# A change to a kernel

A Trainium2 kernel in raw Bass. Each change is traced through the code before it is run; then its result is given, and at the end why.

## The inputs

From the reference program:

~~~python
D_MODEL = 1024
BATCH = 1
SEQ = 256
DEPTH = 1
DEC_BATCH = 1
DEC_SEQ = 1024
PAST_LEN = 128
D_MIX = D_MODEL
POOL_WIDTH = D_MIX // 2
POOL_WINDOWS = (2, 4, 8, 16)
POOL_GROUP = POOL_WIDTH // len(POOL_WINDOWS)
MLSTM_WIDTH = D_MIX - POOL_WIDTH
MLSTM_HEADS = 4
MLSTM_HEAD_DIM = MLSTM_WIDTH // MLSTM_HEADS
CHUNK = 128
N_GATE_COLS = 4 * MLSTM_HEADS
OFF_POOL = 0
OFF_Q = OFF_POOL + POOL_WIDTH
OFF_K = OFF_Q + MLSTM_WIDTH
OFF_V = OFF_K + MLSTM_WIDTH
OFF_O = OFF_V + MLSTM_WIDTH
OFF_G = OFF_O + MLSTM_WIDTH
P_IN = OFF_G + N_GATE_COLS
N_GROUPS = 4
EXPERTS_PER_GROUP = 8
N_EXPERTS = N_GROUPS * EXPERTS_PER_GROUP
TOP_K_INNER = 2
D_EXPERT = D_MODEL // 2
MOE_BLOCK = 128
EPS = 1e-6
kernel_name = "hymba_pool_mlstm_hmoe_encoder"
_drawn_inputs = setup_inputs
def setup_inputs(seed: int = 0) -> dict:
    key = jax.random.key(seed)
    ks = jax.random.split(key, 20)
    f32 = jnp.float32
    nrm = lambda k, shape, s: jax.random.normal(k, shape, f32) * s
    H = MLSTM_HEADS
    i_bias = nrm(ks[6], (DEPTH, 2 * H), 0.1)
    f_bias = jnp.tile(jnp.linspace(3.0, 6.0, H, dtype=f32), 2)[None, :] + nrm(ks[7], (DEPTH, 2 * H), 0.1)
    return {
        "x_prompt": nrm(ks[0], (BATCH, SEQ, D_MODEL), 1.0),
        "x_sample": nrm(ks[1], (DEC_BATCH, DEC_SEQ, D_MODEL), 1.0),
        "norm1_g": 1.0 + nrm(ks[2], (DEPTH, D_MODEL), 0.05),
        "w_in": nrm(ks[3], (DEPTH, D_MODEL, P_IN), D_MODEL ** -0.5),
        "pool_w": nrm(ks[4], (DEPTH, len(POOL_WINDOWS), POOL_GROUP, POOL_GROUP), POOL_GROUP ** -0.5),
        "pool_scale": 1.0 + nrm(ks[5], (DEPTH, POOL_WIDTH), 0.1),
        "gate_b": jnp.concatenate([i_bias, f_bias], axis=-1),
        "head_norm_g": 1.0 + nrm(ks[8], (DEPTH, MLSTM_WIDTH), 0.05),
        "w_out": nrm(ks[9], (DEPTH, D_MIX, D_MODEL), D_MIX ** -0.5),
        "norm2_g": 1.0 + nrm(ks[10], (DEPTH, D_MODEL), 0.05),
        "router_group_w": nrm(ks[11], (DEPTH, D_MODEL, N_GROUPS), D_MODEL ** -0.5),
        "router_group_b": nrm(ks[12], (DEPTH, N_GROUPS), 0.01),
        "router_expert_w": nrm(ks[13], (DEPTH, D_MODEL, N_GROUPS, EXPERTS_PER_GROUP), D_MODEL ** -0.5),
        "router_expert_b": nrm(ks[14], (DEPTH, N_GROUPS, EXPERTS_PER_GROUP), 0.01),
        "expert_w_gate": nrm(ks[15], (DEPTH, N_EXPERTS, D_MODEL, D_EXPERT), D_MODEL ** -0.5),
        "expert_w_up": nrm(ks[16], (DEPTH, N_EXPERTS, D_MODEL, D_EXPERT), D_MODEL ** -0.5),
        "expert_w_down": nrm(ks[17], (DEPTH, N_EXPERTS, D_EXPERT, D_MODEL), D_EXPERT ** -0.5),
        "final_norm_g": 1.0 + nrm(ks[18], (D_MODEL,), 0.05),
    }
def setup_inputs(seed=0):
    import zlib
    import numpy as np
    out = dict(_drawn_inputs(seed))
    spreads = {}
    factors = {'router_group_b': 3.399, 'router_expert_b': 3.554}
    for name, (base, spread) in spreads.items():
        noise = np.random.default_rng([zlib.crc32(name.encode()), seed]).standard_normal(out[name].shape)
        drawn = base * np.exp(spread * noise) if base else spread * noise
        out[name] = __import__('jax').numpy.asarray(drawn.astype(out[name].dtype))
    for name, factor in factors.items():
        out[name] = (out[name] * factor).astype(out[name].dtype)
    return out
~~~

## The kernel

This version passes the check below. Parts that the changes do not touch are left out, as marked.

~~~python
from contextlib import ExitStack
import numpy as np
import concourse.bass as bass
from concourse import mybir
F32 = mybir.dt.float32
F32R = mybir.dt.float32r
BF16 = mybir.dt.bfloat16
I32 = mybir.dt.int32
ALU = mybir.AluOpType
ACT = mybir.ActivationFunctionType
AX = mybir.AxisListType
P = 128
KB = 1024
EPS = 1e-6
MASKED = -1e30
def build(nc, x_prompt, x_sample, norm1_g, w_in, pool_w, pool_scale, gate_b, head_norm_g, w_out,
# ... lines 17 to 20 left out
    T = S0 + S1
    NT = T // P
# ... lines 23 to 28 left out
    GR = router_group_w.shape[2]
    EPG = router_expert_w.shape[3]
    E = GR * EPG
    F = expert_w_gate.shape[3]
    KF = F // P
    NL = GR + E
    CAP = T
    SEGS = [(0, 512), (512, 512), (1024, 256)]
# ... lines 37 to 43 stand in the diff
    ogate_dram = nc.dram_tensor("ogateT", (MW, T), F32).ap()
    rows_dram = nc.dram_tensor("gate_rows", (NT, H // 2, 4, 2, P), F32).ap()
    units_dram = nc.dram_tensor("mlstm_units", (NT, H // 2, P, 5, 2, P), F32).ap()
    def tokens(t, a, b):
        return (a[0, t * P:(t + 1) * P, :] if t < C0 else b[0, (t - C0) * P:(t - C0 + 1) * P, :])
    base = (nc.sbuf_base + 63) // 64 * 64
    top = [base]
    def at(name, off, shape, dt):
        return nc.alloc_sbuf_tensor_at(name, shape, dt, offset=off)
# ... lines 53 to 57 left out
    ident = const("ident", [P, P])
# ... lines 59 to 64 left out
    first_row = const("first_row", [P, 1], I32)
# ... lines 66 to 73 left out
    ramp_i = const("ramp_i", [P, EPG + E], I32)
    ramp = const("ramp", [P, EPG])
    ebase = const("ebase", [P, E])
# ... lines 77 to 87 left out
    ROWS = top[0]
    inter_rows = const("inter_rows", [P, T])
    negm_rows = const("negm_rows", [P, T])
    mixf = at("mixf", ROWS, [P, 2, KD, P], F32)
    rt = at("rt", ROWS + 8 * KB, [P, 512], F32)
    sentinel = at("sentinel", ROWS, [80, E * CAP // 80], I32)
    slot_ramp_i = at("slot_ramp_i", ROWS + 8 * KB, [P, P + 1], I32)
# ... lines 95 to 98 left out
    wts = const("wts", [P, 4, NT])
    chosen = const("chosen", [P, NT, E], BF16)
# ... lines 101 to 103 left out
    xT_hi = at("xT_hi", X0, [P, KD, T], F32R)
    xT_lo = at("xT_lo", X0 + 40 * KB, [P, KD, T], F32R)
    W0 = X0 + 80 * KB
    w_hi = at("w_hi", W0, [P, 4, KD, P], F32R)
    w_lo = at("w_lo", W0 + 16 * KB, [P, 4, KD, P], F32R)
    w_st = at("w_st", W0 + 32 * KB, [P, 2, KD, P], F32)
    Q0 = W0 + 40 * KB
    qT = at("qT", Q0, [P, H, T], F32)
    kT = at("kT", Q0 + 20 * KB, [P, H, T], F32)
    v = at("v", Q0 + 40 * KB, [P, NT, H, P + 1], F32)
# ... lines 114 to 120 left out
    xn = at("xn", A0 + 12 * KB, [P, 2, D], F32)
    g1_b = at("g1_b", A0 + 20 * KB, [P, D], F32)
    junk = at("junk", A0 + 24 * KB, [P, D], F32)
    g_i, g_f, g_e, g_b, g_m = (at(n, A0 + 5 * KB * i, [64, T], F32)
                               for i, n in enumerate(("g_i", "g_f", "g_e", "g_b", "g_m")))
    V0 = Q0 + 40 * KB + 4 * NT * H * (P + 1)
    ev = at("ev", V0, [P, 4, 512], F32)
    END = V0 + 8 * KB
    assert END <= nc.sbuf_usable_end, (END, nc.sbuf_usable_end, R0)
    h_fb = at("h_fb", X0, [P, 2, NT, MW], F32)
    wo_hi = at("wo_hi", X0 + 40 * KB, [P, KD, D], F32R)
    state = at("state", X0 + 72 * KB, [P, 2, H, P + 1], F32)
    dn = at("dn", X0 + 77 * KB, [P, 2, H], F32)
    rdn = at("rdn", X0 + 77 * KB + 64, [P, 2, H], F32)
    wo_lo = at("wo_lo", W0, [P, KD, D], F32R)
    W_ST = W0 + 32 * KB
    ROWS2 = ROWS + 5 * KB
    WGT_F, QI_F, WGT_B, QI_B, KEY_B = range(5)
    stages = [[(at(f"stage{i}", off, [P, 5, 2, P], F32), 0, 5)] for i, off in enumerate((V0, ROWS, ROWS2, W_ST))]
    stages.append([(at("stage4a", V0 + 5 * KB, [P, 3, 2, P], F32), 0, 3), (at("stage4b", W_ST + 5 * KB, [P, 2, 2, P], F32), 3, 5)])
# ... lines 141 to 144 left out
    first_units = at("first_units", X0 + 40 * KB, [P, KD, T], F32)
    units = [at(f"units{i}", Q0 + 6 * KB * i if i < 3 else V0, [P, H // 2, 6, P], F32) for i in range(4)]
# ... lines 147 to 158 left out
    mix_lo = [at("mix_lo0", W_ST + 4 * KB, [P, KD, P], F32R), cbuf("mix_lo1", [P, KD, P], F32R)]
# ... lines 160 to 162 left out
    x1 = at("x1", END - 4 * NT * D, [P, NT, D], F32)
    g2_b = at("g2_b", X0 + 72 * KB, [P, D], F32)
    og = at("og", X0 + 20 * KB, [P, 2, H, P], F32)
    sq_c = at("sq_c", X0 + 36 * KB, [P, D], F32)
# ... lines 167 to 172 left out
    NST, NRG = 12, 6
    gx = mbuf("gx", [P, 2, D])
    yo = mbuf("yo", [P, 2, D])
    sg = mbuf("sg", [P, F])
    hh = mbuf("hh", [P, F])
    e_st = mbuf("e_st", [P, NST, 2, 512])
    e_hi = mbuf("e_hi", [P, NRG, 2, 512], F32R)
    e_lo = mbuf("e_lo", [P, NRG, 2, 512], F32R)
    ex_hi = mbuf("ex_hi", [P, 2, KD, P], F32R)
    ex_lo = mbuf("ex_lo", [P, 2, KD, P], F32R)
    ht_hi = mbuf("ht_hi", [P, 2, KF, P], F32R)
    ht_lo = mbuf("ht_lo", [P, 2, KF, P], F32R)
    rows_to = mbuf("rows_to", [P, NT * E + 1], I32)
# ... lines 186 to 201 stand in the diff
        return psum[:, i:i + 2, :]
    ctx = ExitStack()
    with ctx:
        ctx.enter_context(nc.allow_non_contiguous_dma(reason="one word to a partition"))
        def sem(name):
            return ctx.enter_context(nc.semaphore(name))
        consts_in, norms_in, table_set, rw_done = sem("consts_in"), sem("norms_in"), sem("table_set"), sem("rw_done")
        x_load = [sem(f"x_load{i}") for i in range(3)]
        w_load = [sem(f"w_load{i}") for i in range(2)]
        ev_out = [sem(f"ev_out{i}") for i in range(4)]
        gbias_in = sem("gbias_in")
        small_done, first_load = sem("small_done"), sem("first_load")
        pool_step, consts_done, bias_zero, edges_done, gate_slot_zero = (
            sem(n) for n in ("pool_step", "consts_done", "bias_zero", "edges_done", "gate_slot_zero"))
        sq_done, root_done, xn_done, xt_ready, xhi_done, xlo_done = (
            sem(n) for n in ("sq_done", "root_done", "xn_done", "xt_ready", "xhi_done", "xlo_done"))
        pads_zero, whi_done, wlo_done, proj_ready, act_took, gates_took, v_took = (
            sem(n) for n in ("pads_zero", "whi_done", "wlo_done", "proj_ready", "act_took", "gates_took", "v_took"))
        pooled, mixer_ready, ev_full = sem("pooled"), sem("mixer_ready"), sem("ev_full")
        g_abs, g_exp, g_ln, rows_ready, turned, dec_ready, cols_done, v_ones, inter_done, rows_out = (
            sem(n) for n in ("g_abs", "g_exp", "g_ln", "rows_ready", "turned", "dec_ready", "cols_done", "v_ones",
                             "inter_done", "rows_out"))
        blk_in = [sem(f"blk_in{i}") for i in range(5)]
# ... lines 225 to 231 stand in the diff
        wohi_done, wolo_done = sem("wohi_done"), sem("wolo_done")
        c_in = [sem(f"c_in{i}") for i in range(2)]
        xc_in = [sem(f"xc_in{i}") for i in range(2)]
        hsum_done, hss_done, hroot_done, hrecip_done, hn_done, hT_ready, mixf_done, mixhi_done, mixlo_done = (
            sem(n) for n in ("hsum_done", "hss_done", "hroot_done", "hrecip_done", "hn_done", "hT_ready", "mixf_done",
                             "mixhi_done", "mixlo_done"))
        out_ready, x1_done, x1root_done, xn2_done, x1T_ready, x1T_done, logits_ready, logits_taken = (
            sem(n) for n in ("out_ready", "x1_done", "x1root_done", "xn2_done", "x1T_ready", "x1T_done", "logits_ready",
                             "logits_taken"))
        xn2_out = [sem(f"xn2_out{i}") for i in range(2)]
        list_out = [sem(f"list_out{i}") for i in range(2)]
        chosen_done, rank_ready, slots_done, totals_ready, totals_read, wexp_done = (
            sem(n) for n in ("chosen_done", "rank_ready", "slots_done", "totals_ready", "totals_read", "wexp_done"))
        e_load = [sem(f"e_load{i}") for i in range(NST)]
        first_rows, later_rows = sem("first_rows"), sem("later_rows")
        gx_load = [sem(f"gx_load{i}") for i in range(2)]
        ehi_done, elo_done, piece_used, no_row, gx_zero, ext_ready, exhi_done, exlo_done = (
            sem(n) for n in ("ehi_done", "elo_done", "piece_used", "no_row", "gx_zero",
                             "ext_ready", "exhi_done", "exlo_done"))
        sg_done, h_ready, ht_ready, hthi_done, htlo_done, y_left, y_right, row_picked, row_placed = (
            sem(n) for n in ("sg_done", "h_ready", "ht_ready", "hthi_done", "htlo_done", "y_left", "y_right",
# ... lines 253 to 260 stand in the diff
        U, G, U_LAST, O, K, Q, VV = 0, NG - 1, NG, NG + 1, NG + 1 + H, NG + 1 + 2 * H, NG + 1 + 3 * H
        NSL = VV + H
        COL = {U: 0, U_LAST: (NG - 1) * P, Q: PW, K: PW + MW, VV: PW + 2 * MW, O: PW + 3 * MW}
        GATES = PW + 4 * MW
        N_EDGE = sum(w - 1 for w in WINDOWS)
        N_CONST = 7
# ... lines 267 to 348 left out
        def slot_loads(i, b):
            return 8 * i + 16 - 8 * b
# ... lines 351 to 357 left out
        def gu_piece(i, c):
            if isinstance(i, int) and i == 0:
                return c, c, c % NRG, 1
            return 12 * i - 4 + c, (8 + c) % NST, (2 + c) % NRG, i + c // 4
        def down_piece(i, c):
            return 12 * i + 4 + c, 4 + c, (4 + c) % NRG, i + 1
        def last_piece(i, c):
            return 12 * i + 8 + c, 8 + c, (2 + c) % NRG, i + 1
        @block.sync
        def _(sp):
# ... lines 368 to 405 left out
            for m in range(G + 1, NSL - 2):
                slice_in(m)
                for kind, after, ready, rows in ((0, K + 1, rows_ready, negm_rows), (1, Q + 2, inter_done, inter_rows)):
                    if m == after:
                        sp.wait_ge(ready, 1)
                        for d in range(2):
                            for pair in range(H // 2):
                                r = 32 * d + 2 * pair
                                sp.dma_start(rows_dram[:, pair, 2 * d + kind, :, :].rearrange("c h n -> h c n"),
                                             rows[r:r + 2, :].rearrange("h (c n) -> h c n", n=P)).then_inc(rows_out, 16)
            def block_in(i):
# ... lines 417 to 427 left out
                rows = rows_dram[ck, pair, :, :, :]
# ... lines 429 to 470 left out
            def x_again(i):
# ... lines 472 to 474 left out
                sp.dma_start(x1[:, t, :], tokens(t, x_prompt, x_sample)).then_inc(xc_in[i % 2], 16)
# ... lines 476 to 519 left out
            def piece_in(piece, src, d2):
                number, slot, _, _ = piece
                wait(sp, elo_done, number - NST + 1)
                dst = e_st[:, slot, :, :]
                sp.dma_start(dst if d2 else dst.rearrange("p a n -> p (a n)"), src).then_inc(e_load[slot], 16)
            def gu_in(i, c):
                w = expert_w_up if c % 2 else expert_w_gate
                kk = 2 * (c // 2)
                piece_in(gu_piece(i, c), w[0, bass.ds(expert_at(i), 1), :, :]
                         .rearrange("a (p k) n -> p (a k) n", k=KD)[:, kk:kk + 2, :], True)
            def down_in(piece, e, c):
                piece_in(piece, expert_w_down[0, bass.ds(expert_at(e), 1), :, :]
# ... lines 532 to 538 left out
            for i in range(2):
                sp.wait_ge(xn2_out[i], 32 * (NT // 2))
# ... lines 541 to 547 left out
            blocks = list_dram.rearrange("(r p e) a -> p r (e a)", p=P, e=E)
            sp.dma_start(rows_to[:, 0:E], blocks[:, 0, :]).then_inc(first_rows, 16)
            for c in range(4):
                gu_in(1, c)
            sp.dma_start(rows_to[:, E:NT * E].rearrange("p (r e) -> p r e", e=E),
# ... lines 553 to 561 left out
            n_half = load_half_steps(sp)
            with sp.Fori(2, n_half) as j:
                step(2 * j)
                step(2 * j + 1)
            last = 2 * n_half - 1
            for c in range(4):
                down_in(last_piece(last, c), last, c)
            sp.dma_start(gf_b[:, :], final_norm_g.rearrange("(a d) -> a d", a=1).broadcast_to([P, D])).then_inc(norms_in, 16)
# ... lines 570 to 583 stand in the diff
                sp.wait_ge(f_done, t + 1)
                sp.dma_start(tokens(t, y_prompt, y_sample), x1[:, t, :]).then_inc(f_out, 16)
            sp.wait_ge(f_out, 16 * NT)
        @block.gpsimd
        def _(pool):
            def x_in_tile(t):
# ... lines 590 to 594 left out
            pool.memset(ident[:, :], 0.0).then_inc(pool_step, 1)
            pool.wait_ge(pool_step, 1)
            pool.affine_select(out=ident[:, :], in_=ident[:, :], compare_op=ALU.not_equal, fill=1.0, base=0,
# ... lines 598 to 606 left out
            for tile, value in ((laterb[:, :], 1.0), (edge[:, :, :], 1.0)):
                pool.memset(tile, value).then_inc(pool_step, 1)
            pool.wait_ge(pool_step, 3)
# ... lines 610 to 616 left out
            pool.iota(rowval[:, :, :], pattern=[[T, 2], [P, NT]], base=0, channel_multiplier=1).then_inc(consts_done, 1)
            pool.iota(sentinel[:, :], pattern=[[0, E * CAP // 80 // P], [1, P]], base=2 * T,
                      channel_multiplier=0).then_inc(pool_step, 1)
            pool.iota(ramp_i[:, 0:EPG], pattern=[[-1, EPG]], base=EPG, channel_multiplier=0).then_inc(pool_step, 1)
            pool.iota(ramp_i[:, EPG:EPG + E].rearrange("p (g e) -> p g e", g=GR), pattern=[[1, GR], [GR, EPG]], base=0,
                      channel_multiplier=0).then_inc(pool_step, 1)
            pool.wait_ge(pool_step, 6)
            pool.tensor_copy(ramp[:, :], ramp_i[:, 0:EPG]).then_inc(consts_done, 1)
            pool.tensor_copy(ebase[:, :], ramp_i[:, EPG:EPG + E]).then_inc(consts_done, 1)
            pool.iota(slot_ramp_i[:, 0:P], pattern=[[E, P]], base=0, channel_multiplier=0).then_inc(pool_step, 1)
            pool.iota(slot_ramp_i[:, P:P + 1], pattern=[[0, 1]], base=0, channel_multiplier=1).then_inc(pool_step, 1)
            pool.wait_ge(pool_step, 8)
            pool.tensor_copy(slot_ramp[:, :], slot_ramp_i[:, 0:P]).then_inc(pool_step, 1)
            pool.memset(token_parts[:, :, 3], 1.0).then_inc(pool_step, 1)
            for i in range(NT):
                pool.tensor_copy(token_parts[:, i, 0:1], slot_ramp_i[:, P:P + 1])
                pool.memset(token_parts[:, i, 1:2], float(order[i])).then_inc(pool_step, 1)
            for part, size in enumerate((float(T), -float(T))):
                pool.memset(turn_sizes[:, part:part + 1], size).then_inc(pool_step, 1)
            for part, size in enumerate((1.0, float(P), 0.0, -2.0 * T)):
                pool.memset(part_sizes[:, part:part + 1], size).then_inc(pool_step, 1)
            pool.wait_ge(pool_step, 26)
            pool.dma_start(list_dram.rearrange("(q n) a -> q (n a)", q=80), sentinel[:, :]).then_inc(table_set, 16)
# ... lines 640 to 644 left out
            pool.wait_ge(table_set, 16)
# ... lines 646 to 652 left out
            def entries_out(i):
                pool.wait_ge(slots_done, 2 * i + 2)
                for k in range(2):
                    pool.indirect_dma_start(
                        out=list_dram, out_offset=bass.IndirectOffsetOnAxis(ap=slot_i[:, i, k:k + 1], axis=0),
                        in_=entry[:, order[i], k:k + 1], in_offset=None).then_inc(list_out[i % 2], 16)
            for i, t in enumerate(order):
# ... lines 660 to 663 left out
                for copy in range(2):
                    pool.dma_start(xn2_dram[copy * T + t * P:copy * T + (t + 1) * P, :],
                                   xn2[:, i % 2, :]).then_inc(xn2_out[i % 2], 16)
                if i >= 1:
                    entries_out(i - 1)
            for i in range(2):
                pool.wait_ge(xn2_out[i], 32 * (NT // 2))
            def rows_in(i, b):
                wait(pool, ext_ready, 2 * i - 2)
# ... lines 673 to 680 stand in the diff
                    rows = row_of[:, b:b + 1]
                pool.indirect_dma_start(
                    out=gx[:, b, :], out_offset=None, in_=xn2_dram,
                    in_offset=bass.IndirectOffsetOnAxis(ap=rows, axis=0),
                    bounds_check=2 * T - 1, oob_is_err=False).then_inc(gx_load[b], 16)
            def rows_out(i, b):
                pool.wait_ge(y_left, i + 1)
                pool.wait_ge(y_right, i + 1)
                pool.tensor_copy(row_to[:, b:b + 1], rows_to[:, bass.ds(i, 1)]).then_inc(row_placed, 1)
                pool.wait_ge(row_placed, i + 1)
                pool.sem_inc(pool_past, 1)
# ... lines 692 to 743 stand in the diff
        def _(pe):
            def product3(out, a, b, start, stop):
                (a_hi, a_lo), (b_hi, b_lo) = a, b
                pe.matmul(out, a_hi, b_hi, start=start, stop=False)
                pe.matmul(out, a_hi, b_lo, start=False, stop=False)
                return pe.matmul(out, a_lo, b_hi, start=False, stop=stop)
            def one_row(row):
                return ident[0:64, row:row + 1].broadcast_to([64, P])
            def x_transposes(t):
# ... lines 753 to 755 left out
                for k in range(KD):
                    last = pe.transpose(psum[:, 4 + 2 * (t % 2) + k // 4, (k % 4) * P:(k % 4 + 1) * P],
                                        xn[:, t % 2, k:D:KD], ident[:, :])
                last.then_inc(xt_ready, 1)
            pe.wait_ge(consts_done, 1)
            def keep_warm(count):
                for _ in range(count):
                    pe.matmul(psum[:, 3, 0:P], ident[:, :], ident[:, :], start=True, stop=True)
# ... lines 764 to 786 left out
            def block_scores(i):
# ... lines 788 to 797 left out
                for hh_ in range(2):
                    pe.transpose(psum[:, 4 + i % 4, hh_ * P:(hh_ + 1) * P], kT[:, 2 * pair + hh_, tok], ident[:, :])
# ... lines 800 to 891 left out
            def x1_transposes(t):
# ... lines 893 to 895 left out
                for k in range(KD):
                    last = pe.transpose(psum[:, 5 + k // 4, (k % 4) * P:(k % 4 + 1) * P], x1[:, order[t], k:D:KD],
                                        ident[:, :])
# ... lines 899 to 909 left out
            def ranks(t):
                pe.wait_ge(chosen_done, t + 1)
                for t2 in range(t):
                    pe.matmul(psum[:, 7, 64:64 + E], onesb[:, :], chosen[:, t2, :], start=(t2 == 0), stop=False)
                pe.matmul(psum[:, 7, 64:64 + E], laterb[:, :], chosen[:, t, :], start=(t == 0),
# ... lines 915 to 918 left out
            def keep_busy(count):
                for n in range(count):
                    pe.matmul(psum[:, 4, :], mix_hi[1][:, n % KD, :], mix_hi[1][:, 0:4, :], start=True, stop=True)
# ... lines 922 to 947 left out
            keep_busy(4)
            x1_transposes(NT - 1)
            ranks(NT - 2)
            keep_busy(3)
            router(NT - 1)
            keep_busy(18)
            ranks(NT - 1)
            pe.wait_ge(slots_done, 2 * NT - 1)
            for t in range(NT):
                last = pe.matmul(psum[:, 7, 200:204], one_hot_rows[:, t, :], token_parts[:, t, :], start=(t == 0),
                                 stop=(t == NT - 1))
            last.then_inc(totals_ready, 1)
# ... lines 960 to 970 stand in the diff
                for half in range(2):
                    for k in range(4 * half, 4 * half + 4):
                        last = pe.transpose(psum[:, 2 + half, (k % 4) * P:(k % 4 + 1) * P], gx[:, b, k:D:KD], ident[:, :])
                    last.then_inc(ext_ready, 1)
            def gate_up(i, b):
                wait(pe, h_ready, i)
                for c in range(8):
                    if c % 4 == 0:
                        pe.wait_ge(exlo_done, 2 * i + 1 + c // 4)
                    number, _, r, _ = gu_piece(i, c)
                    pe.wait_ge(elo_done, number + 1)
# ... lines 982 to 986 left out
            def down(piece, i, b, turned=None):
# ... lines 988 to 990 left out
                for c in range(4):
                    number, _, r, _ = piece(c)
                    pe.wait_ge(elo_done, number + 1)
# ... lines 994 to 999 left out
            def h_turn(i):
                pe.wait_ge(h_ready, i + 1)
                for k in range(KF):
                    last = pe.transpose(psum[:, 6, k * P:(k + 1) * P], hh[:, k:F:KF], ident[:, :])
# ... lines 1004 to 1009 left out
            keep_busy(5)
# ... lines 1011 to 1016 left out
            n_half = load_half_steps(pe)
            with pe.Fori(2, n_half) as j:
                step(2 * j, 0)
                step(2 * j + 1, 1)
            last_i = 2 * n_half - 1
            down(lambda c: last_piece(last_i, c), last_i, 1)
        @block.scalar
        def _(act):
            steps = [0]
            def link(ins):
                steps[0] += 1
                ins.then_inc(act_step, 1)
                act.wait_ge(act_step, steps[0])
# ... lines 1030 to 1214 left out
            def hi_part(piece):
                number, slot, r, loads = piece
                act.wait_ge(e_load[slot], 16 * loads)
                wait(act, piece_used, number - NRG + 1)
                act.activation(e_hi[:, r, :, :], e_st[:, slot, :, :], ACT.Copy).then_inc(ehi_done, 1)
# ... lines 1220 to 1224 left out
            for t in range(NT + 1):
# ... lines 1226 to 1233 left out
                if t == NT:
                    act.wait_ge(xn2_done, NT)
                    for c in range(4):
                        hi_part(gu_piece(0, c))
# ... lines 1238 to 1255 left out
            def y_half(i, b, whole):
                act.wait_ge(piece_used, whole)
                wait(act, y_out[b], outs_before(i, b))
                act.activation(yo[:, b, 0:512], psum[:, 4, :], ACT.Copy).then_inc(y_left, 1)
            def silu(i):
                act.wait_ge(piece_used, gu_piece(i, 7)[0] + 1)
                wait(act, h_ready, i)
                act.activation(sg[:, :], psum[:, 0, :], ACT.Silu).then_inc(sg_done, 1)
            def step(i, b, split=0):
                for c in range(split, 2):
                    hi_part(gu_piece(i, c))
                if not split:
                    hi_part(gu_piece(i, 2))
                if not isinstance(i, int) or i >= 2:
                    y_half(i - 2, b, down_piece(i - 1, 3)[0] + 1)
                for c in range(max(split, 3), 8):
                    hi_part(gu_piece(i, c))
# ... lines 1273 to 1277 left out
            for c in range(4, 6):
                hi_part(gu_piece(0, c))
            ex_hi_part(0, 0)
            for c in range(6, 8):
                hi_part(gu_piece(0, c))
            for c in range(4):
                hi_part(gu_piece(1, c))
# ... lines 1285 to 1290 left out
            n_half = load_half_steps(act)
            with act.Fori(2, n_half) as j:
                step(2 * j, 0)
                step(2 * j + 1, 1)
            last_i = 2 * n_half - 1
            for c in range(4):
                hi_part(last_piece(last_i, c))
                if c == 0:
# ... lines 1299 to 1305 stand in the diff
                act.activation(wts[:, 3, t:t + 1], wts[:, 2, t:t + 1], ACT.Sqrt, bias=epsc[:, :],
                               scale=1.0 / D).then_inc(f_root, 1)
        @block.vector
        def _(dve):
            steps = [0]
            def link(ins):
                steps[0] += 1
                ins.then_inc(dve_step, 1)
                dve.wait_ge(dve_step, steps[0])
            def w_part(m):
                dve.wait_ge(whi_done, m + 1)
                dve.tensor_tensor(w_lo[:, m % 4, :, :], w_st[:, m % 2, :, :], w_hi[:, m % 4, :, :].bitcast(F32),
                                  ALU.subtract).then_inc(wlo_done, 1)
            def x_part(t):
                dve.wait_ge(xhi_done, t + 1)
                b = 4 + 2 * (t % 2)
                for half in range(2):
                    k = slice(4 * half, 4 * half + 4)
                    ins = dve.tensor_tensor(xT_lo[:, k, t * P:(t + 1) * P],
                                            psum[:, b + half, :].rearrange("p (k n) -> p k n", k=4),
                                            xT_hi[:, k, t * P:(t + 1) * P].bitcast(F32), ALU.subtract)
# ... lines 1327 to 1333 left out
            def x_norm(t):
# ... lines 1335 to 1338 left out
                dve.scalar_tensor_tensor(out=xn[:, t % 2, :], in0=x_in[:, t % 3, :], scalar=stat[:, 1, t:t + 1],
                                         in1=g1_b[:, :], op0=ALU.mult, op1=ALU.mult).then_inc(xn_done, 1)
# ... lines 1341 to 1358 left out
            def pool_group(g):
# ... lines 1360 to 1363 left out
                link(dve.tensor_tensor(ps_a[:, 1:PADW], src[:, 0:PADW - 1], src[:, 1:PADW], ALU.add))
                lo, hi, cur = 1, PADW, 0
                while 2 * r < w:
                    lo, hi = lo + r, hi - r
                    link(dve.tensor_tensor(bufs[1 - cur][:, lo:hi], bufs[cur][:, lo - r:hi - r],
                                           bufs[cur][:, lo + r:hi + r], ALU.add))
                    cur, r = 1 - cur, 2 * r
                sums = bufs[cur]
                for seq, length in enumerate((S0, S1)):
                    for c, e in ((pos[seq], 0), (pos[seq] + length - 8, 8)):
                        ins = dve.tensor_tensor(sums[:, c:c + 8], sums[:, c:c + 8], edge[:, g, e:e + 8], ALU.mult)
# ... lines 1375 to 1398 left out
            def gates_in(s, n):
# ... lines 1400 to 1404 left out
                dve.tensor_scalar(g_f[:, a:a + length], psum[64:P, n % 4, 0:length], gbias[:, 1:2], None,
                                  ALU.add).then_inc(gates_took, 1)
# ... lines 1407 to 1417 left out
            def gate_rows_stabilised():
# ... lines 1419 to 1431 left out
                dve.wait_ge(table_set, 16)
# ... lines 1433 to 1441 left out
                dve.tensor_tensor(mlast[:, :], mprev[:, :], mlast[:, :], ALU.subtract).then_inc(rows_ready, 1)
# ... lines 1443 to 1460 left out
            for n, (kind, m, s) in enumerate(proj):
# ... lines 1462 to 1472 left out
                if kind == "g" and s == NS - 1:
                    dve.wait_ge(gates_took, 3)
                    dve.scalar_tensor_tensor(out=g_e[:, :], in0=g_f[:, :], scalar=-1.0, in1=g_f[:, :],
                                             op0=ALU.mult, op1=ALU.min).then_inc(g_abs, 1)
# ... lines 1477 to 1483 left out
            dve.tensor_tensor(rw[:, :, :], rw[:, :, :], g2_cols[:, :].unsqueeze(2).broadcast_to([P, KD, NL]),
                              ALU.mult).then_inc(rw_done, 1)
# ... lines 1486 to 1513 left out
            def head_sum(i):
                t = order[i]
                dve.wait_ge(h_done, complete_after(t))
                dve.tensor_tensor(h_fb[:, 0, t, :], h_fb[:, 0, t, :], h_fb[:, 1, t, :], ALU.add).then_inc(hsum_done, 1)
# ... lines 1518 to 1529 left out
            def mix_lo_part(i):
                b = i % 2
                dve.wait_ge(mixhi_done, i + 1)
                dve.tensor_tensor(mix_lo[b][:, :, :], mixf[:, b, :, :], mix_hi[b][:, :, :].bitcast(F32),
                                  ALU.subtract).then_inc(mixlo_done, 1)
            summed = 0
            for n in range(NU):
# ... lines 1537 to 1542 left out
                if i is not None:
                    dve.wait_ge(wohi_done, i + 1)
                    dve.tensor_tensor(wo_lo[:, i, :], w_st[:, i % 2, :, :].rearrange("p k n -> p (k n)"),
                                      wo_hi[:, i, :].bitcast(F32), ALU.subtract).then_inc(wolo_done, 1)
# ... lines 1547 to 1553 left out
            def residual(i):
# ... lines 1555 to 1558 left out
                dve.tensor_tensor(x1_t, x1_t, two(2 * b), ALU.add).then_inc(x1_done, 1)
            def second_norm(i):
# ... lines 1561 to 1563 left out
                if i >= 2:
                    dve.wait_ge(xn2_out[b], 32 * (i // 2))
                if i == 0:
                    dve.wait_ge(norms_in, 32)
                dve.scalar_tensor_tensor(out=xn2[:, b, :], in0=x1[:, t, :], scalar=stat[:, 3, i:i + 1],
                                         in1=g2_b[:, :], op0=ALU.mult, op1=ALU.mult).then_inc(xn2_done, 1)
# ... lines 1570 to 1581 left out
            def route(t):
                dve.wait_ge(logits_ready, t + 1)
                wait(dve, chosen_done, t)
                dve.scalar_tensor_tensor(out=rt[:, 16:16 + NL], in0=psum[:, 7, 0:NL], scalar=stat[:, 3, t:t + 1],
                                         in1=rbias[:, :], op0=ALU.mult, op1=ALU.add).then_inc(logits_taken, 1)
# ... lines 1587 to 1594 left out
                link(dve.scalar_tensor_tensor(out=esel2, in0=oh_e[:, 0:EPG], scalar=MASKED, in1=esel,
                                              op0=ALU.mult, op1=ALU.add))
# ... lines 1597 to 1599 left out
                dve.scalar_tensor_tensor(out=entry[:, order[t], :], in0=turn_sizes[:, :], scalar=swap,
                                         in1=rowval[:, :, order[t]], op0=ALU.mult, op1=ALU.add)
                dve.tensor_tensor(rd21[:, order[t]:order[t] + 1], etop2, etop, ALU.subtract)
                for k in range(2):
                    ins = dve.tensor_tensor(both[:, k * E:(k + 1) * E].rearrange("p (g e) -> p g e", g=GR),
                                            oh_g.unsqueeze(2).broadcast_to([P, GR, EPG]),
                                            oh_e[:, k * EPG:(k + 1) * EPG].unsqueeze(1).broadcast_to([P, GR, EPG]),
                                            ALU.mult)
                link(ins)
                dve.tensor_tensor(chosen[:, t, :], both[:, 0:E], both[:, E:2 * E], ALU.add).then_inc(chosen_done, 1)
            def list_rows(t):
                dve.wait_ge(rank_ready, t + 1)
                wait(dve, slots_done, 2 * t)
                link(dve.scalar_tensor_tensor(out=rank, in0=psum[:, 7, 64:64 + E], scalar=float(E), in1=ebase[:, :],
                                              op0=ALU.mult, op1=ALU.add))
                dve.tensor_copy(token_parts[:, t, 2:3], both[:, E:E + 1])
                dve.scalar_tensor_tensor(out=one_hot_rows[:, t, :], in0=slot_ramp[:, :], scalar=rank[:, 0:1],
                                         in1=chosen[:, t, 0:1].broadcast_to([P, P]), op0=ALU.is_equal,
                                         op1=ALU.mult).then_inc(slots_done, 1)
                link(dve.tensor_tensor(prod.rearrange("p (k e) -> p k e", k=2), both.rearrange("p (k e) -> p k e", k=2),
                                       rank.unsqueeze(1).broadcast_to([P, 2, E]), ALU.mult))
                link(dve.tensor_reduce(slot_f, prod.rearrange("p (k e) -> p k e", k=2), AX.X, ALU.add))
                dve.tensor_copy(slot_i[:, t, :], slot_f).then_inc(slots_done, 1)
            def lo_part(piece):
                number, slot, r, _ = piece
                dve.wait_ge(ehi_done, number + 1)
                dve.tensor_tensor(e_lo[:, r, :, :], e_st[:, slot, :, :], e_hi[:, r, :, :].bitcast(F32),
                                  ALU.subtract).then_inc(elo_done, 1)
# ... lines 1628 to 1647 left out
            link(dve.tensor_tensor(rt[:, 324:328], psum[:, 7, 200:204], part_sizes[:, :], ALU.mult))
            link(dve.tensor_reduce(rt[:, 328:329], rt[:, 324:328], AX.X, ALU.add))
            dve.tensor_scalar(first_row[:, :], rt[:, 328:329], 2.0 * T, None, ALU.add).then_inc(totals_read, 1)
            dve.wait_ge(totals_ready, 2)
            link(dve.tensor_reduce(rt[0:1, 330:331], psum[0:1, 5, 0:E], AX.X, ALU.max))
            link(dve.tensor_scalar(half_steps[0:1, 1:2], rt[0:1, 330:331], -1.0, None, ALU.add))
# ... lines 1654 to 1656 left out
            def ex_lo_part(i, b):
                for half in range(2):
                    k = slice(4 * half, 4 * half + 4)
                    dve.wait_ge(exhi_done, 2 * i + 1 + half)
                    dve.tensor_tensor(ex_lo[:, b, k, :], psum[:, 2 + half, :].rearrange("p (k n) -> p k n", k=4),
                                      ex_hi[:, b, k, :].bitcast(F32), ALU.subtract).then_inc(exlo_done, 1)
            def ht_lo_part(i, b):
                dve.wait_ge(hthi_done, i + 1)
                dve.tensor_tensor(ht_lo[:, b, :, :], psum[:, 6, :].rearrange("p (k n) -> p k n", k=KF),
                                  ht_hi[:, b, :, :].bitcast(F32), ALU.subtract).then_inc(htlo_done, 1)
            def y_half(i, b, whole):
# ... lines 1668 to 1679 stand in the diff
                if not split:
                    lo_part(gu_piece(i, 2))
                if not isinstance(i, int) or i >= 2:
                    y_half(i - 2, b, down_piece(i - 1, 3)[0] + 1)
                for c in range(max(split, 3), 8):
# ... lines 1685 to 1693 stand in the diff
            link(dve.tensor_tensor(wts[:, 2, :], wts[:, 0, :], wts[:, 1, :], ALU.mult))
            link(dve.reciprocal(wts[:, 0, :], wts[:, 2, :]))
            link(dve.tensor_tensor(wts[:, 1, :], wts[:, 0, :], rd21[:, :], ALU.mult))
# ... lines 1697 to 1719 stand in the diff
            step(2, 0)
            step(3, 1)
            n_half = load_half_steps(dve)
            with dve.Fori(2, n_half) as j:
                step(2 * j, 0)
                step(2 * j + 1, 1)
            last_i = 2 * n_half - 1
            for c in range(4):
# ... lines 1728 to 1744 stand in the diff
                if t == 0:
# ... lines 1746 to 1752 stand in the diff
                    late_sum(t)
                if t >= 1:
                    final_norm(t - 1)
_INS = ["x_prompt", "x_sample", "norm1_g", "w_in", "pool_w", "pool_scale", "gate_b", "head_norm_g", "w_out",
        "norm2_g", "router_group_w", "router_group_b", "router_expert_w", "router_expert_b",
        "expert_w_gate", "expert_w_up", "expert_w_down", "final_norm_g"]
def kernel(**inputs):
# ... lines 1760 to 1765 left out
    for name in _INS:
        a = _np.ascontiguousarray(inputs[name])
        arrays[f"in_{name}_dram"] = a
        args.append(nc.dram_tensor(f"in_{name}_dram", a.shape, _mybir.dt.from_np(a.dtype), kind="ExternalInput").ap())
    for i, name in enumerate(("x_prompt", "x_sample")):
        args.append(nc.dram_tensor(f"out_{i}_dram", inputs[name].shape, _mybir.dt.float32, kind="ExternalOutput").ap())
# ... lines 1772 to 1774 left out
~~~

## The check

Each version is built for the chip and then run in the instruction-level simulator with its race detector on. The run must end, and the outputs must be finite and agree with the reference within bounds. A version can fail by a data race, a semaphore race, a deadlock, NaN or inf, wrong values, a read of memory that it has not written, or a refusal by the build. The simulator fills memory that was never written with NaN and refuses most reads of bytes that still belong to an earlier tile.

## Change 1, to the kernel above

~~~diff
--- before.py
+++ after.py
@@ -37,7 +37,6 @@
     SPANS = SEGS + [(0, 256), (256, 256)]
     assert (NT, KD, NG, H, KF, E) == (10, 8, 4, 4, 4, 32) and D == 1024
     xn2_dram = nc.dram_tensor("xn2_scratch", (2 * T, D), F32).ap()
-    w_dram = nc.dram_tensor("entry_weights", (2 * T, 1), F32).ap()
     y_dram = nc.dram_tensor("expert_rows", (2 * T, D), F32).ap()
     list_dram = nc.dram_tensor("row_lists", (CAP * E, 1), I32).ap()
     pooled_dram = nc.dram_tensor("pooledT", (PW, T), F32).ap()
@@ -186,16 +185,13 @@
     row_of = mbuf("row_of", [P, 2], I32)
     row_to = mbuf("row_to", [P, 2], I32)
     assert m_off[0] <= END - 4 * NT * D
-    w_rows = at("w_rows", ROWS, [2 * NT, P], F32)
-    w_row = at("w_row", ROWS + KB, [P, 2], F32)
     gf_b = at("gf_b", ROWS + 4 * KB, [P, D], F32)
-    N_ADDED = 5
     def spare(slot):
         return e_st[:, slot, :, :].rearrange("p a n -> p (a n)")
     def early_slot(t):
-        return t - N_ADDED
+        return t
     def late_slot(t):
-        return (5 + t) % NST
+        return (NT + t) % NST
     SQUARES = 3
     psum = nc.alloc_psum_tensor("psum", [P, 8, 512], F32)
     def two(i):
@@ -225,7 +221,6 @@
         blk_out = [sem(f"blk_out{i}") for i in range(5)]
         masked, kq_ready, wgt_done, s_done = (sem(n) for n in ("masked", "kq_ready", "wgt_done", "s_done"))
         unit_in = [sem(f"unit_in{i}") for i in range(4)]
-        rows_added = [sem(f"rows_added{i}") for i in range(NT // 2)]
         num_ready, kv_ready, rdn_done, state_done, h_done = (
             sem(n) for n in ("num_ready", "kv_ready", "rdn_done", "state_done", "h_done"))
         wo_load = [sem(f"wo_load{i}") for i in range(2)]
@@ -253,8 +248,6 @@
                              "row_picked", "row_placed"))
         y_out = [sem(f"y_out{i}") for i in range(2)]
         f_out, f_sum, f_root, f_done = sem("f_out"), sem("f_sum"), sem("f_root"), sem("f_done")
-        weights_step = sem("weights_step")
-        factor_in = [sem(f"factor_in{i}") for i in range(2)]
         pool_past = sem("pool_past")
         dve_step, act_step = sem("dve_step"), sem("act_step")
         block = ctx.enter_context(nc.Block())
@@ -570,14 +563,16 @@
             sp.wait_ge(elo_done, down_piece(last, 3)[0] + 1)
             for b in range(2):
                 sp.wait_ge(y_out[b], 16 * n_half - 32)
-            for t in range(N_ADDED, NT):
+            for t in range(NT):
                 slot = early_slot(t)
+                if slot >= 8:
+                    sp.wait_ge(elo_done, last_piece(last, slot - 8)[0] + 1)
                 sp.dma_start(spare(slot), y_dram[t * P:(t + 1) * P, :]).then_inc(e_load[slot], 16)
             for b in range(2):
                 sp.wait_ge(y_out[b], 16 * n_half)
             for t in range(NT):
                 slot = late_slot(t)
-                if slot < NT - N_ADDED:
+                if slot < NT:
                     sp.wait_ge(f_sum, slot + 1)
                 sp.dma_start(spare(slot), y_dram[T + t * P:T + (t + 1) * P, :]).then_inc(e_load[slot], 16)
             for t in range(NT):
@@ -673,8 +668,6 @@
                 if isinstance(i, int):
                     rows = rows_to[:, i:i + 1] if i else first_row[:, :]
                 else:
-                    pool.wait_ge(factor_in[b], slot_loads(i - 2, b))
-                    pool.sem_inc(pool_past, 1)
                     pool.tensor_copy(row_of[:, b:b + 1], rows_to[:, bass.ds(i, 1)]).then_inc(row_picked, 1)
                     pool.wait_ge(row_picked, i - 4)
                     pool.sem_inc(pool_past, 1)
@@ -692,52 +685,26 @@
                 pool.indirect_dma_start(
                     out=y_dram, out_offset=bass.IndirectOffsetOnAxis(ap=row_to[:, b:b + 1], axis=0),
                     in_=yo[:, b, :], in_offset=None, bounds_check=2 * T - 1, oob_is_err=False).then_inc(y_out[b], 16)
-            def weights_in(i, b):
-                if isinstance(i, int):
-                    rows = rows_to[:, i:i + 1] if i else first_row[:, :]
-                else:
-                    rows = row_of[:, b:b + 1]
-                pool.indirect_dma_start(
-                    out=w_row[:, b:b + 1], out_offset=None, in_=w_dram,
-                    in_offset=bass.IndirectOffsetOnAxis(ap=rows, axis=0),
-                    bounds_check=2 * T - 1, oob_is_err=False).then_inc(factor_in[b], 16)
-            def add_rows(t):
-                pool.dma_start(x1[:, t, :], y_dram[t * P:(t + 1) * P, :], accum_op=ALU.add).then_inc(rows_added[t], 16)
             pool.wait_ge(gx_zero, 1)
             pool.wait_ge(totals_read, 1)
             rows_in(0, 0)
             pool.sem_inc(pool_step, 1)
             entries_out(NT - 1)
-            pool.wait_ge(weights_step, 3)
-            pool.dma_start(w_dram.rearrange("(q p) a -> q (p a)", p=P), w_rows[:, :]).then_inc(table_set, 16)
-            pool.wait_ge(table_set, 32)
-            weights_in(0, 0)
             pool.wait_ge(first_rows, 16)
             rows_in(1, 1)
-            weights_in(1, 1)
             pool.wait_ge(no_row, 1)
             pool.wait_ge(later_rows, 16)
             rows_in(2, 0)
             rows_in(3, 1)
             rows_out(0, 0)
-            weights_in(2, 0)
-            weights_in(3, 1)
             rows_in(4, 0)
             rows_out(1, 1)
-            weights_in(4, 0)
             n_half = load_half_steps(pool)
             with pool.Fori(2, n_half) as j:
                 rows_in(2 * j + 1, 1)
                 rows_out(2 * j - 2, 0)
-                weights_in(2 * j + 1, 1)
                 rows_in(2 * j + 2, 0)
                 rows_out(2 * j - 1, 1)
-                weights_in(2 * j + 2, 0)
-            for b in range(2):
-                pool.wait_ge(y_out[b], 16 * n_half - 32)
-                pool.sem_inc(pool_past, 1)
-            for t in range(N_ADDED):
-                add_rows(t)
             rows_out(2 * n_half - 2, 0)
             rows_out(2 * n_half - 1, 1)
         @block.tensor
@@ -960,11 +927,7 @@
             for t in range(NT):
                 last = pe.matmul(psum[:, 5, 0:E], onesb[:, :], chosen[:, t, :], start=(t == 0), stop=(t == NT - 1))
             last.then_inc(totals_ready, 1)
-            keep_busy(8)
-            pe.wait_ge(weights_step, 1)
-            pe.transpose(psum[0:2 * NT, 7, 0:P], wts[:, 0:2, :].rearrange("p k t -> p (k t)"),
-                         ident[:, :]).then_inc(weights_step, 1)
-            keep_busy(12)
+            keep_busy(20)
             def ex_transposes(i, b):
                 pe.wait_ge(gx_load[b], slot_loads(i, b))
                 wait(pe, exlo_done, 2 * i)
@@ -1299,7 +1262,7 @@
                     y_half(last_i - 1, 0, down_piece(last_i, 3)[0] + 1)
             y_half(last_i, 1, last_piece(last_i, 3)[0] + 1)
             for t in range(NT):
-                act.wait_ge(f_sum, NT - N_ADDED + t + 1)
+                act.wait_ge(f_sum, NT + t + 1)
                 if t >= 1:
                     act.wait_ge(f_root, t)
                 link(act.activation(spare(SQUARES), x1[:, t, :], ACT.Square, accum_out=wts[:, 2, t:t + 1]))
@@ -1668,12 +1631,10 @@
                 dve.wait_ge(piece_used, whole)
                 wait(dve, y_out[b], outs_before(i, b))
                 dve.tensor_copy(yo[:, b, 512:1024], psum[:, 5, :]).then_inc(y_right, 1)
-            def hidden(i, b):
+            def hidden(i):
                 dve.wait_ge(sg_done, i + 1)
-                dve.wait_ge(factor_in[b], slot_loads(i, b))
                 wait(dve, ht_ready, i)
-                dve.scalar_tensor_tensor(out=hh[:, :], in0=psum[:, 1, :], scalar=w_row[:, b:b + 1], in1=sg[:, :],
-                                         op0=ALU.mult, op1=ALU.mult).then_inc(h_ready, 1)
+                dve.tensor_tensor(hh[:, :], psum[:, 1, :], sg[:, :], ALU.mult).then_inc(h_ready, 1)
             def step(i, b, split=0):
                 for c in range(split, 2):
                     lo_part(gu_piece(i, c))
@@ -1685,9 +1646,20 @@
                     lo_part(gu_piece(i, c))
                 for c in range(4):
                     lo_part(down_piece(i, c))
-                hidden(i, b)
+                hidden(i)
                 ex_lo_part(i + 1, 1 - b)
                 ht_lo_part(i, b)
+            dve.wait_ge(pool_step, 27)
+            for c in range(4):
+                lo_part(gu_piece(0, c))
+            dve.memset(rows_to[:, NT * E:NT * E + 1], 2 * T).then_inc(no_row, 1)
+            ex_lo_part(0, 0)
+            for c in range(4, 8):
+                if c == 5:
+                    dve.wait_ge(xn2_out[0], 32 * (NT // 2))
+                lo_part(gu_piece(0, c))
+            for c in range(4):
+                lo_part(gu_piece(1, c))
             dve.wait_ge(wexp_done, 1)
             dve.tensor_scalar(wts[:, 1, :], rd21[:, :], 1.0, None, ALU.add)
             link(dve.tensor_reduce(wts[:, 0, :], rgs[:, :, :], AX.X, ALU.add))
@@ -1697,23 +1669,8 @@
             link(dve.tensor_tensor(wts[:, 2, :], wts[:, 1, :], wts[:, 0, :], ALU.subtract))
             link(dve.tensor_tensor(wts[:, 2, :], wts[:, 2, :], swapped[:, :], ALU.mult))
             link(dve.tensor_tensor(wts[:, 0, :], wts[:, 0, :], wts[:, 2, :], ALU.add))
-            dve.tensor_tensor(wts[:, 1, :], wts[:, 1, :], wts[:, 2, :], ALU.subtract).then_inc(weights_step, 1)
-            link(dve.memset(w_row[:, :], 0.0))
-            dve.wait_ge(pool_step, 27)
-            for c in range(4):
-                lo_part(gu_piece(0, c))
-                if c == 1:
-                    dve.wait_ge(weights_step, 2)
-                    dve.tensor_copy(w_rows[:, :], psum[0:2 * NT, 7, 0:P]).then_inc(weights_step, 1)
-            dve.memset(rows_to[:, NT * E:NT * E + 1], 2 * T).then_inc(no_row, 1)
-            ex_lo_part(0, 0)
-            for c in range(4, 8):
-                if c == 5:
-                    dve.wait_ge(xn2_out[0], 32 * (NT // 2))
-                lo_part(gu_piece(0, c))
-            for c in range(4):
-                lo_part(gu_piece(1, c))
-            hidden(0, 0)
+            link(dve.tensor_tensor(wts[:, 1, :], wts[:, 1, :], wts[:, 2, :], ALU.subtract))
+            hidden(0)
             ex_lo_part(1, 1)
             ht_lo_part(0, 0)
             step(1, 1, split=4)
@@ -1728,17 +1685,16 @@
                 lo_part(last_piece(last_i, c))
                 if c == 0:
                     y_half(last_i - 1, 0, down_piece(last_i, 3)[0] + 1)
-            y_half(last_i, 1, last_piece(last_i, 3)[0] + 1)
             def early_sum(t):
                 slot = early_slot(t)
                 dve.wait_ge(e_load[slot], 16 * (last_i + 2))
-                dve.tensor_tensor(x1[:, t, :], x1[:, t, :], spare(slot), ALU.add).then_inc(f_sum, 1)
+                dve.scalar_tensor_tensor(out=x1[:, t, :], in0=spare(slot), scalar=wts[:, 0, t:t + 1], in1=x1[:, t, :],
+                                         op0=ALU.mult, op1=ALU.add).then_inc(f_sum, 1)
             def late_sum(t):
                 slot = late_slot(t)
-                if t < N_ADDED:
-                    dve.wait_ge(rows_added[t], 16)
-                dve.wait_ge(e_load[slot], 16 * (last_i + (3 if slot < NT - N_ADDED else 2)))
-                dve.tensor_tensor(x1[:, t, :], x1[:, t, :], spare(slot), ALU.add).then_inc(f_sum, 1)
+                dve.wait_ge(e_load[slot], 16 * (last_i + (3 if slot < NT else 2)))
+                dve.scalar_tensor_tensor(out=x1[:, t, :], in0=spare(slot), scalar=wts[:, 1, t:t + 1], in1=x1[:, t, :],
+                                         op0=ALU.mult, op1=ALU.add).then_inc(f_sum, 1)
             def final_norm(t):
                 dve.wait_ge(f_root, t + 1)
                 link(dve.reciprocal(wts[:, 3, t:t + 1], wts[:, 3, t:t + 1]))
@@ -1746,7 +1702,9 @@
                     dve.wait_ge(norms_in, 48)
                 dve.scalar_tensor_tensor(out=x1[:, t, :], in0=x1[:, t, :], scalar=wts[:, 3, t:t + 1],
                                          in1=gf_b[:, :], op0=ALU.mult, op1=ALU.mult).then_inc(f_done, 1)
-            for t in range(N_ADDED, NT):
+            early_sum(0)
+            y_half(last_i, 1, last_piece(last_i, 3)[0] + 1)
+            for t in range(1, NT):
                 early_sum(t)
             for t in range(NT + 1):
                 if t < NT:
~~~

### Trace

1. Hunks in order.
 - `w_dram`, `w_rows`, `w_row` and `N_ADDED` go. `early_slot(t)` becomes `t`, `late_slot(t)` becomes `(NT + t) % NST`. `SQUARES = 3` stays as context.
 - Semaphores `rows_added`, `weights_step`, `factor_in` go.
 - SP: early loads now cover t = 0..9, with an `elo_done` wait for slots 8 and 9; late loads use `slot < NT`.
 - Pool: the `factor_in` wait, `weights_in`, `add_rows` and the `w_dram` store go.
 - PE: the weight transpose into bank 7 becomes `keep_busy(20)`.
 - ACT: the tail waits for `f_sum` at `NT + t + 1`.
 - DVE: `hidden` loses its scalar; the weight chain moves after the first `lo_part`s; `early_sum`/`late_sum` become weighted; `early_sum(0)` precedes the last `y_half`.

2. Is weighting at the end the same arithmetic? The old factor scaled hh per row before the down product, which is linear, so scaling y per token is equal. The old store laid `wts[:, 0:2, :]` out as "(k t)" rows, token t*P+p at k*T. The new sums use `wts[:, 0, t:t + 1]` with `y_dram[t * P:...]` and `wts[:, 1, ...]` with `y_dram[T + t * P:...]`, against `x1[:, t, :]`. These are the same rows. ACT's tail writes only `wts` rows 2 and 3, so rows 0 and 1 survive. Values agree.

3. Are the new operands legal? `spare(slot)`, `wts` and `x1` are all SBUF, on 128 partitions from partition 0. `hidden` reads one PSUM tensor, bank 1, plus `sg`. VectorE may take one PSUM input, so both forms stand.

4. Does removing the `factor_in` wait free `row_of` too early? `rows_in(i, b)` for symbolic i begins with `wait(pool, ext_ready, 2 * i - 2)`. At i = 7 that is 12, which is both halves of blocks 0..5, and PE's transposes of block 5 waited on `gx_load[1]`. The gather of block 5, last reader of `row_of[:, 1:2]`, has therefore landed. `row_picked` at i - 4 counts 1 at i = 5, 2 at i = 6. Ordered.

5. Does every removed increment lose its waits as well? `weights_step` values 1, 2 and 3 all vanish from PE, DVE and Pool; `table_set` at 32 goes with its store, and DVE's printed wait asks only 16. `pool_step` 27 still comes from `pool.sem_inc(pool_step, 1)`. The printed uses balance; left-out lines cannot be checked.

6. Does the moved weight chain starve anyone? DVE now runs `lo_part` for pieces 0..11 and `ex_lo_part(0, 0)` before `wexp_done`. PE's `gate_up(0)` needs only `elo_done` and `exlo_done`, so pieces 0..7 get used and the ring of 6 advances; pieces 8..11 need `piece_used` no higher than 6. `hidden(0)` followed these same parts before. No printed cycle appears.

7. Load counts. Slots 0..3 end with `gu_piece(last, 4..7)`, loads last + 1; slots 4..7 with `down_piece(last, c)`, last + 1; slots 8..11 with `last_piece`, last + 1. The early load brings slots 0..9 to last + 2, matching `16 * (last_i + 2)`. Late slots are 10, 11, 0, 1, 2, 3, 4, 5, 6, 7 for t = 0..9: slots 10 and 11 reach last + 2, slots 0..7 reach last + 3, matching the conditional. The values are exact.

8. May SP overwrite the weight pieces? Slots 0..7 follow `elo_done` at `down_piece(last, 3)[0] + 1`. Slots 8 and 9 follow the added wait for `last_piece` 0 and 1. Slots 10 and 11 follow `y_out[b]` at 16 * n_half, which needs `y_right` for the last block, hence `piece_used` through `last_piece(last_i, 3)`, hence its `elo_done`. Covered.

9. Does `early_sum(0)` before the last `y_half` deadlock? It needs `e_load[0]`, which needs `y_out` at 16 * n_half - 32, meaning blocks through 2 * n_half - 5. Their halves are evacuated by the end of the step loop, and Pool sends them by the end of its own loop. SP's slot 8 wait needs `last_piece` parts, which DVE finishes before `early_sum(0)`. No cycle.

10. ACT's scratch in the tail: who else uses slot 3? ACT runs `act.activation(spare(SQUARES), x1[:, t, :], ACT.Square, ...)`, so each of t = 0..9 writes all of `e_st[:, 3, :, :]`. Before the change, early slots were 0..4 and late slots 5..11, 0, 1, 2; slot 3 had only its early load, summed before ACT's first square. After it, late t = 5 has slot (10 + 5) % 12 = 3. SP issues that load of `y_dram[T + 5 * P:...]` once `sp.wait_ge(f_sum, 4)` passes.

11. Does anything order the two? ACT's first square waits for `f_sum` 11: ten early sums and `late_sum(0)`. It does not wait on `e_load[3]` or `f_sum` 16. SP's load into slot 3 waits on `f_sum` 4 and on `y_out`, and on none of ACT's squares. So the DMA write and the ACT writes for t = 0..4 into the same 4 KB per partition are unordered. DVE's `late_sum(5)` waits only for `e_load[3]`, then reads slot 3, while ACT's squares t = 0..4 may be writing. Squares of t = 5 onward wait for `f_sum` 16 or more, after `late_sum(5)`, so only the first five are loose.

12. Could `f_root` close it? ACT waits `f_root` for its own earlier tile; DVE runs `final_norm(t - 1)` after `late_sum(t)`. So `late_sum(5)` follows `final_norm(3)`, which waits for `f_root` 4, that is after squares 0..3. That orders DVE's read after those writes but not the DMA's write, and square 4, waiting on `f_sum` 15, is given by `late_sum(4)` and races `late_sum(5)`'s read directly. The conflict remains.

13. The remaining change, `keep_busy(20)`, writes bank 4 as the previous calls did and drops bank 7's last transpose; nothing printed reads that transpose any more.

14. Weighing: weights, counts and waits elsewhere hold. Slot 3 is shared by ACT's squares and the late load of tile 5 without an order on any schedule. If the data landed before a square, `late_sum(5)` would also add squares and give wrong values, but the unordered accesses should be reported first. The forecast is a data race.

Verdict before the run: it fails with a data race (chance of passing: 4 in 100).

### Result

The version failed with a data race.

~~~text
RaceCondition: Single-core race (core 0)
WRITE(e_st_145) without proper synchronization with prior op WRITE(e_st_145) that updates e_load3 to 544, but this WRITE only waited on e_load3 >= 528. The prior op is SDMA packets on HWDGE queue of SP (qSPDynamicHW) engines 0,1,2,3,4,5,6,7,8,9,10,11,12,13,14,15 (#555 on engine 0).
Prior Instruction I-822 :  SP DMACopy wait:S[f_sum]>=4 out=[dt.float32@e_st_145_set+3072:[[12288, 128], [1, 1024]]] in=[dt.float32@expert_rows_set+1966080:[[1024, 128], [1, 1024]]] queue=qSPDynamicHW mode=Copy oob_is_err=True cce_op=AluOpType.bypass single_packet=False ant_dge_precooked=True  update:S[e_load3]+=16
Current Instruction I-6555 : ACT Activation wait:S[f_sum]>=11 out=[dt.float32@e_st_145_set+3072:[[12288, 128], [1, 1024]], dt.float32@wts_89_set+20:[[40, 128], [1, 1]]] in=[dt.float32@x1_137_set:[[10240, 128], [1, 1024]], 0, 1, 0] func=ActivationFunctionType.Square  update:S[act_step]++1
~~~

## Trying a fix

Step 10 names it: f_sum >= 11 leaves ACT's square at e_load3 >= 528, unordered with tile 5's load into slot 3 that raises it to 544. A repair can use a slot without a late load; slot 8's only tail load is summed before f_sum reaches 11.

~~~diff
--- before.py
+++ after.py
@@ -193,5 +193,5 @@
     def late_slot(t):
         return (NT + t) % NST
-    SQUARES = 3
+    SQUARES = 8
     psum = nc.alloc_psum_tensor("psum", [P, 8, 512], F32)
     def two(i):
~~~

Late loads use slots 10, 11 and 0 to 7, so no DMA writes slot 8 after its early load. `early_sum(8)` waits for that load and reads it, and ACT's first square waits for all ten early sums through f_sum 11. No count, wait or space total changes. The remaining risk is a second fault later in the tail, or wrong values from the new weighting, since the run stopped at the first square; the counts traced above make either unlikely. Chance of passing: 93 in 100.

The patched version failed with a data race.

~~~text
RaceCondition: Single-core race (core 0)
READ(x1_137) without proper synchronization with prior op WRITE(x1_137) which is DVE instruction #1349, but this READ is only synchronized with DVE instructions through #1348.
Prior Instruction I-8387 : DVE TensorScalarPtr wait:S[e_load1]>=R[DVE_tmp_8375] out=[dt.float32@x1_137_set+1024:[[10240, 128], [1, 1024]]] in=[dt.float32@e_st_145_set+1024:[[12288, 128], [1, 1024]], dt.float32@wts_89_set+1:[[40, 128], [1, 1]], dt.float32@x1_137_set+1024:[[10240, 128], [1, 1024]]] op0=AluOpType.mult reverse0=False op1=AluOpType.add reverse1=False apply_transpose=False is_tensor_scalar_addr=False is_scalar_tensor_tensor=True is_tensor_tensor_scan=False negate_second_output=False  update:S[f_sum]++1
[cut]
~~~

### A second try, on top of the first

The slot 3 fault is gone, and one that it hid now shows. The writer of x1 at offset 1024, from e_st slot 1, is `early_sum(1)`, #1349. The message is cut before the reader; it is likely `late_sum(1)`, the next printed read of tile 1. Its load into slot 11 waits for `y_out` at 16 * n_half, hence for the last `y_half`, which change 1 puts between `early_sum(0)` and `early_sum(1)`: that covers DVE only through #1348. The first wait on ACT, `f_root` in `final_norm(0)`, comes after `late_sum(1)` and covers the later tiles. Tile 1 formerly came through `rows_added`, without an early DVE sum. A repair can make DVE wait for its own early sums; `f_sum` at NT before the late loop does so for every tile.

~~~diff
--- before.py
+++ after.py
@@ -1707,4 +1707,5 @@
             for t in range(1, NT):
                 early_sum(t)
+            dve.wait_ge(f_sum, NT)
             for t in range(NT + 1):
                 if t < NT:
~~~

Exactly ten early sums raise `f_sum` to NT, so the wait completes and covers every x1 tile before `late_sum(0)`; all late increments are ordered after it. Their loads need only blocks through 2 * n_half - 5 and `lo_part`s that DVE issues earlier, so no deadlock follows. `final_norm` still has `f_root`. The cut reader, a still later fault or the values are the remaining risk, and a small one, since the other tail reads trace as ordered. Chance of passing: 92 in 100.

The patched version passed the check.

The pass confirms both edits together: no late load uses slot 8, and DVE waits for its early sums. The wait was not run without `SQUARES = 8`, and the patched version was not run on a chip. The patch cures both faults. At NT the wait also holds `late_sum(0)` behind `early_sum(9)`, which the second message does not ask for; a wait for 2 before `late_sum(1)` would cover the named write. "The first wait on ACT" holds only after the early sums: `lo_part` waits on `ehi_done` earlier. That the cut reader is `late_sum(1)` stays likely.

## Why change 1 failed

A wait orders an engine only behind what the counted increments cover: ACT's waits on `f_sum` for squares 0 to 4 cover the slot's early load, not its late one. Before the change slot 3 had no late load.

A chip can be harmed: `late_sum(5)` follows `final_norm(3)`, which needs squares 0..3, so a load that landed earlier is overwritten before it is read. The deciding rule comes from the code and message; the Trainium skill's page "DMA: Bandwidth & Descriptors" adds that only the full completion semaphore says the data landed.

The second rule concerns one engine, here DVE: a read after its own write needs a wait or an explicit drain; the skill's page "VectorE: DVE Perf Modes" names a semaphore. It also measured that one intervening DVE op removes the stale read; here `early_sum(2)` to `early_sum(9)` and `late_sum(0)` intervene, so by that measurement a chip may not show this stale read even without the added wait. Before the change the early tiles 5 to 9 were read again only after `final_norm(0)` had waited for `f_root`.

The trace in hindsight. Steps 10 to 12 decided it: slot 3 is given to late tile 5 as well as to ACT's squares, and squares 0 to 4 have no wait on that load. Step 11 goes too far where it lets squares 0 to 3 still be writing at `late_sum(5)`'s read; step 12 narrows that to square 4. Step 14's "waits elsewhere hold" goes too far: `early_sum(1)` writes an `x1` tile that `late_sum(1)` reads on the same engine, and the printed code has no wait between them that covers the write. The second message names that write; the patched version's `dve.wait_ge(f_sum, NT)` supplies the wait. Step 12's further conflict, square 4 against `late_sum(5)`'s read, is not named by a message and is not run on its own; in the patched version it is gone, as the squares lie in slot 8. Steps 4 to 6 rested on printed lines only, with parts of the PE and Pool code left out; that no deadlock arises there is in keeping with the pass in the simulator.

To carry over. When a change renumbers which slots of a reused buffer are loaded, recompute every fixed slot in that buffer that serves as scratch, and check that each load into the slot, with its reader, is ordered either before or after the scratch writes and their readers. Where it also makes one engine update the same tile twice, find the wait that covers the first write.
